# A change to a kernel

A Trainium2 kernel in raw Bass. Each change is traced through the code before it is run; then its result is given, and at the end why.

## The inputs

From the reference program:

~~~python
D_MODEL = 1024
BATCH = 1
SEQ = 256
DEPTH = 1
EPS = 1e-6
CONV_WIDTH = D_MODEL
CONV_K = 3
GDN_HEADS = 8
GDN_DK = 128
GDN_DV = 128
GDN_CONV_K = 4
GDN_CHUNK = 64
GDN_QK = GDN_HEADS * GDN_DK
GDN_VW = GDN_HEADS * GDN_DV
D_FF = 256 * ((8 * D_MODEL // 3 + 255) // 256)
FFN_CONV_K = 3
IN_SPLITS = (CONV_WIDTH, CONV_WIDTH, CONV_WIDTH, GDN_QK, GDN_QK, GDN_VW, GDN_VW, GDN_HEADS, GDN_HEADS, D_MODEL, D_MODEL)
IN_WIDTH = sum(IN_SPLITS)
ATT_GROUPS = ((128, 1), (512, 4), (2048, 16))
ATT_HEADS_PER_GROUP = 4
ATT_HEADS = ATT_HEADS_PER_GROUP * len(ATT_GROUPS)
ATT_HEAD_DIM = 128
ATT_BLOCK = 128
ATT_W = ATT_HEADS * ATT_HEAD_DIM
ATT_OUT_W = ATT_HEADS_PER_GROUP * ATT_HEAD_DIM
RET_HEADS = 4
RET_QK_DIM = D_MODEL // RET_HEADS
RET_V_DIM = 2 * D_MODEL // RET_HEADS
RET_QK_W = RET_HEADS * RET_QK_DIM
RET_V_W = RET_HEADS * RET_V_DIM
RET_CHUNK = 128
D_FF_2 = 4 * D_MODEL
IN_W = sum(IN_SPLITS_2)
_drawn_inputs = setup_inputs
def setup_inputs(seed=0):
    out = dict(first_inputs(seed))
    for name, value in second_inputs(seed + 1).items():
        if name != "x":
            out[name + "_2"] = value
    return out
def setup_inputs(seed=0):
    import zlib
    import numpy as np
    out = dict(_drawn_inputs(seed))
    spreads = {}
    factors = {'gdn_norm_g': 7.382,
     'norm_ffn_g': 3.359,
     'norm1_g_2': 3.732,
     'q_norm_g_2': 8.0,
     'k_norm_g_2': 8.0,
     'ret_gn_g_2': 21.916,
     'ret_gn_b_2': 21.526,
     'norm2_g_2': 11.662}
    for name, (base, spread) in spreads.items():
        noise = np.random.default_rng([zlib.crc32(name.encode()), seed]).standard_normal(out[name].shape)
        drawn = base * np.exp(spread * noise) if base else spread * noise
        out[name] = jnp.asarray(drawn.astype(out[name].dtype))
    for name, factor in factors.items():
        out[name] = (out[name] * factor).astype(out[name].dtype)
    return out
~~~

## The kernel

This version passes the check below. Parts that the changes do not touch are left out, as marked.

~~~python
from contextlib import ExitStack
import numpy as np
import concourse.bass as bass
from concourse import mybir
ALU = mybir.AluOpType
ACT = mybir.ActivationFunctionType
AX = mybir.AxisListType
F32 = mybir.dt.float32
F32R = mybir.dt.float32r
P = 128
D = 1024
S = 256
# ... lines 13 to 46 left out
SEQ = plan()
NB = len(SEQ)
AT = {key: n for n, key in enumerate(SEQ)}
# ... lines 50 to 91 left out
RING = [key for key in SEQ if key[0] not in ACCUM and not (key[0] == "pb" and key[1] % 2 == 0)]
# ... lines 93 to 97 left out
def schedule():
# ... lines 99 to 132 left out
        put(19 + l, "level", l)
    put(24, "lastlevel")
    put(24, "uw")
    put(25, "state", 0)
    put(26, "wstate", 1)
    put(27, "state", 1)
    put(28, "wstate", 2)
    put(29, "state", 2)
    put(29, "o", 0)
    put(30, "wstate", 3)
    put(31, "o", 1)
    for q in range(4):
        put(31 + q // 2, "osq", q)
        put(33 + q // 2, "onorm", q)
    for j in range(4):
        n = AT[("x", j)]
        put(n, "gatec", j)
        put(n + 1, "mixc", j)
        put(AT[("ga", j)], "sig", "ga", j)
        n = AT[("gb", j)]
        put(n + 1, "sig", "gb", j)
    for j in range(4):
        n = AT[("z", j)]
        put(n, "zg", j)
        put(AT[("wb", j)], "mix", j)
        put(AT[("wo", 2 + j // 2)], "res1", j)
    put(AT[("wb", 0)], "xres")
    put(AT[("wo", 3)] + 1, "norm", 1)
    for j in range(FF1):
        n = AT[("u1", j)]
        put(n, "conv3", j)
        put(n + 1, "gate1", j)
        put(n + 1, "ffn1", j)
        put(n + 2, "low1", j)
    for step, q, j in (("res2", 0, 8), ("sum2", 0, 8), ("res2", 1, 9), ("res2", 2, 10), ("wl", AT[("d1", 9)] + 3, 10),
                       ("sum2", 1, 10), ("sum2", 2, 10), ("res2", 3, 10), ("sum2", 3, 10)):
        put(AT[("d1", j)], step, q)
    put(AT[("d1", 10)] + 1, "norm", 2)
    for n in todo:
        todo[n].sort(key=lambda item: {"gate1": 0, "ffn1": 2}.get(item[0], 1))
    for kind in ("qa", "ka"):
        for j in range(6):
            n = AT[(kind, j)]
            put(n, "sqh", kind, j)
            put(n + 2, "rmsh", kind, j)
    put(AT[("ka", 0)], "x2")
    put(AT[("qa", 1)], "rtok")
    n = AT[("kr", 0)]
    for i in range(10):
        if i < 8:
            put(n + i, "att_s", i)
        if 1 <= i < 9:
            put(n + i, "att_t", i - 1)
        if i >= 2:
            put(n + i, "att_o", i - 2)
    n = AT[("vr", 2)]
    for h in range(RH):
        put(n + h, "ret_s", h)
    for i in range(8):
        put(AT[("gr", i)] + 1, "silur", i)
    n = AT[("gr", 3)]
    for i in range(10):
        if i < 8:
            put(n + i, "ret_b", i)
            put(n + i, "ret_o", i)
        if i >= 2:
            put(n + i, "ret_x", i - 2)
        if 1 <= i < 9:
            put(n + i, "ret_t", i - 1)
    for kind in ("ta", "tb"):
        for j in range(4):
            put(AT[(kind, j)], "sig", kind, j)
    put(AT[("pa", 1)], "ma")
    for j in range(4):
        put(AT[("pb", 2 * j + 1)], "mix2", j)
        put(AT[("w2", 2 + j // 2)], "res3", j)
    put(AT[("w2", 3)] + 1, "norm", 3)
    for j in range(16):
        put(AT[("u2", j)], "ffn2", j)
    for q in range(4):
# ... lines 213 to 219 stand in the diff
LOW_LATE = {n: [n + 3] for n in (AT[("d1", 8)], AT[("d1", 10)])}
for _n in (AT[("wo", 3)], AT[("w2", 3)]):
    LOW_LATE[_n - 1], LOW_LATE[_n] = [], [_n + 2, _n + 3]
LOW_LATE[AT[("d1", 9)]] = []
ORDER = [item for n in range(-1, NB) for item in TODO[n]]
OWN = {"gatec": ("x",), "conv3": ("u1",)}
SIG = {a: i for i, a in enumerate([o[1] for o in ORDER if o[0] == "sig"])}
SILU = {a: i for i, a in enumerate([o[1] for o in ORDER if o[0] == "silu"])}
CONV, TAPS = {}, {}
_n = 0
for _step, _a in ORDER:
    if _step in ("tap4", "gatec", "conv3"):
        _a = OWN.get(_step, ()) + _a
        CONV[_a] = len(CONV)
        _n += 6 if _step == "tap4" else 4
        TAPS[_a] = _n
CONV_KEY = {i: a for a, i in CONV.items()}
HEADN = {a: i for i, (_, a) in enumerate([o for o in ORDER if o[0] in ("hsq", "onorm", "rmsh")])}
SEMS = """
ab abT aba aqz abh abl abv abw am ao as at bag bs bst cum cv  dec dr dt eg ev f1 f1h f2 f2h fp fq2 fs  g2z g3
gc gg gs gtok h h0 half hln hsum  kk lt m2 m20 m2h ma mask mc md mm ms ms0 mx mx0 mxh nl nm nsum o oa oah oc
og ogh on onr or orh out pa_ par pb_ pc pe pn pt qd qk r1 r2 r3 raw0 raw1 raw2 raw3 rawh rb rd res4 rg ri rl ro row rr rs rsp rt rtT
rtk rtp ry s0 sc sg silu sp sq sqh sqp sqr sr ss ss0 ssa st t0c tap tb tk tok tsa uw uwp vb nrw nrh nr r2c rb2 rh vn warm wh wh0 wl wl0 xq ws x0 x0h
x1 x1h x2 x3 x3h xT xTb xb xbh xres ya yah zp zs
""".split()
def program(nc, wts, par_d, x_d, abw_d, sums_d, mask_d, md_d, dr_d, out_d):
    with ExitStack() as ctx:
        def sb(name, shape, dt=F32, own=None):
            return (own or ctx).enter_context(nc.sbuf_tensor(name, shape, dt))
        sem = {name: ctx.enter_context(nc.semaphore("s_" + name)) for name in SEMS}
        with ExitStack() as own:
            wl = sb("wl", [P, SLOTS, 16, P], F32R, own)
        raw = sb("raw", [P, SLOTS, 16, P])
        wh = sb("wh", [P, SLOTS, 16, P], F32R)
        head = sb("head", [P, 8 + KT * S])
        gmix, xT = head[:, 0:8], head[:, 8:].rearrange("p (k s) -> p k s", k=KT)
        par = sb("par", [P, NPAR])
        rb, rfin, lnt = sb("rb", [P, S]), sb("rfin", [P, S]), sb("lnt", [P, S])
        y = [sb(f"y{i}", [P, 2, S]) for i in range(2)]
        acc = [sb(f"acc{i}", [P, 2, S]) for i in range(2)]
        e = [sb(f"e{i}", [P, 2, S]) for i in range(2)]
        t2 = [sb(f"t2{i}", [P, 2, S]) for i in range(2)]
        sq = [sb(f"sq{i}", [P, 2, S]) for i in range(2)]
        onesr = sb("onesr", [P, P], F32R)
        ss = [sb(f"ss{i}", [P, 2, S]) for i in range(2)]
        small = sb("small", [P, 40])
        rtok = sb("rtok", [P, 2])
        Yh, Yl = sb("Yh", [P, KT, S], F32R), sb("Yl", [P, KT, S], F32R)
        with ExitStack() as own:
            Xh, Xl = sb("Xh", [P, KT, S], F32R, own), sb("Xl", [P, KT, S], F32R, own)
        xf = sb("xf", [P, 4096])
        dr = xf[:, 2048:3072].rearrange("p (h i) -> p h i", h=4)
        md = xf[:, 3072:3840].rearrange("p (g i) -> p g i", g=3)
        ST = [xf[:, a:a + 384] for a in (0, 384, 1024, 1408)]
        with ExitStack() as own:
            ga_ = sb("gdn", [P, 8, KT, S], F32, own)
        with ExitStack() as own:
            sb("below", [P, 4, KT, S], F32, own)
            abh, abl = sb("abh", [P, KT, 64], F32R, own), sb("abl", [P, KT, 64], F32R, own)
        with ExitStack() as own:
            sb("under", [P, 3 * KT * S], F32, own)
            identr, negc = sb("identr", [P, P], F32R, own), sb("negc", [P, CHUNK], F32R, own)
            R2 = sb("R2", [P, 2, CHUNK], F32R, own)
            selw = sb("selw", [P, H1, P], F32R, own)
        with ExitStack() as own:
            Zh, Zl = sb("Zh", [P, KT, S], F32R, own), sb("Zl", [P, KT, S], F32R, own)
        sc = sb("mix2", [P, 16384])
        with ExitStack() as own:
            cg, bg = sb("cg", [P, 2, S], F32, own), sb("bg", [P, 2, S], F32, own)
            abt, R = sb("abt", [64, S], F32, own), sb("R", [P, S], F32R, own)
            gtok = sb("gtok", [P, 2, P], F32, own)
            NR = sb("NR", [P, S], F32R, own)
        Oh, Ol = sb("Oh", [P, 4, S], F32R), sb("Ol", [P, 4, S], F32R)
        def full(i):
            return ga_[:, i]
        def tiles(i):
            return ga_[:, i].rearrange("p h (t m) -> p h t m", t=2)
        qn, kn, vv, qd, DT, LT, AQ = (full(i) for i in (0, 1, 2, 4, 5, 6, 7))
        SI, KD, VB, TI, KBE, U, WT, OT = (tiles(0), tiles(1), tiles(2), tiles(3), tiles(5), tiles(6), tiles(3), full(5))
        sgb, xres = full(0), full(3)
# ... lines 300 to 338 left out
        psA = [psP[i // 2][:, i % 2] for i in range(6)]
# ... lines 340 to 354 left out
        def ring(key):
            return psA[3] if key == ("qa", 2) else psS[GRP[key] % 2]
# ... lines 357 to 371 left out
            sp.dma_start(head[:, 8 + 4 * S:], x_d[:, 8 + 4 * S:]).then_inc(sem["xTb"], 16)
            sp.dma_start(raw[:, 0, 8:16], wts[0][:, 8:16]).then_inc(sem["raw0"], 16)
            def load(n):
                if n >= SLOTS:
                    sp.wait_ge(sem["mm"], n - SLOTS + 1)
                sp.dma_start(raw[:, n % SLOTS], wts[n]).then_inc(sem[f"raw{n % SLOTS}"], 16)
            load(1)
            sp.dma_start(par[:], par_d).then_inc(sem["par"], 16)
            load(2)
            sp.dma_start(abw, abw_d).then_inc(sem["abw"], 16)
            for n in range(3, NB):
                load(n)
                if n == 3:
                    sp.wait_ge(sem["ss"], 1)
                    sp.wait_ge(sem["x0"], KT)
                    sp.dma_start(sums, sums_d).then_inc(sem["gc"], 16)
                if n == AT[("x", 2)]:
                    sp.dma_start(mask, mask_d).then_inc(sem["mask"], 16)
                if n == AT[("wb", 2)]:
                    sp.wait_ge(sem["vn"], 6)
                    sp.dma_start(xres, x_d[:, 8:].rearrange("p (k s) -> p k s", k=KT)).then_inc(sem["xres"], 16)
                if n == AT[("ka", 0)]:
                    sp.wait_ge(sem["mm"], AT[("d1", 10)] + 1)
                    sp.dma_start(xf[:, 2048:3072], dr_d).then_inc(sem["dr"], 16)
                    sp.dma_start(xf[:, 3072:3840], md_d).then_inc(sem["md"], 16)
            for q in range(4):
                sp.wait_ge(sem["res4"], q + 1)
                sp.dma_start(pair(out_d, q), pair(xT, q)).then_inc(sem["out"], 16)
            sp.wait_ge(sem["out"], 64)
        @block.tensor
        def _(pe):
            OPER = {}
            for kind in COL1:
                OPER[kind] = (Xh, Xl, "x0", lambda k: k + 1)
            OPER["ga"] = OPER["gb"] = OPER["x"]
            OPER["wa"] = (Yh, Yl, "ya", lambda k: k // 2 + 1)
            OPER["wb"] = (Yh, Yl, "og", lambda k: k // 2 + 1)
            OPER["wo"] = (Xh, Xl, "mx", lambda k: k // 2 + 1)
            OPER["u1"] = (Yh, Yl, "x1", lambda k: k + 1)
            for kind in COL2:
                OPER[kind] = (Yh, Yl, "xb", lambda k: k + 1)
            OPER["w2"] = (Yh, Yl, "m2", lambda k: k // 2 + 1)
            OPER["u2"] = (Xh, Xl, "x3", lambda k: k + 1)
            def operand(kind, k):
                if kind == "d1":
                    h, l = ((Xh, Xl), (Zh, Zl), (Xh, Xl))[k // 8]
                    return h, l, k % 8, "f1", k + 1
                if kind == "d2":
                    h, l = ((Yh, Yl), (Zh, Zl))[k // 8 % 2]
                    return h, l, k % 8, "f2", k // 2 + 1
                if kind == "pa":
                    return Oh, Ol, k, "oa", 8
                if kind == "pb":
                    h, l = ((Zh, Zl), (Xh, Xl))[k // 8]
                    return h, l, k % 8, "or", 2 * (k // 4) + 2
                h, l, s, v = OPER[kind]
                return h, l, k, s, v(k)
            def begin(n, prs, bank, steps_at):
                passes = ((wh, Xh), (wh, Xl), (wl, Xh))
                if n:
                    pe.wait_ge(sem["wh"], n + 1)
                    if n == 2:
                        pe.wait_ge(sem["ev"], 1)
                for half, (w_high, w_low) in enumerate((("wh0", "wl0"), ("wh", "wl")) if n == 0 else (("wh", "wl"),)):
                    if n == 0:
                        pe.wait_ge(sem[w_high], 1)
                    for i, (w, x) in enumerate(passes):
                        if i == 2:
                            pe.wait_ge(sem[w_low], n + 1 if n else 1)
                        for p in range(8 * half, 8 * half + 8) if n == 0 else range(16):
                            k, c = prs[p]
                            if n == 0 and i < 2 and c % 2 == 0:
                                pe.wait_ge(sem[("x0h", "x0")[i]], k + 1)
                            if i == 1 and p in steps_at:
                                step, a = steps_at[p]
                                steps[step](*a)
                            mm = pe.matmul(bank[:, p % 2], w[:, n, p, :], x[:, k, :], start=(p == 0 and i == 0),
                                           stop=(p >= 14 and i == 2), skip_group_check=True)
                return mm
            def pause(n):
# ... lines 452 to 458 stand in the diff
                          for part in (((b,) for b in range(2)) if step == "level" else ((),))]
                at = [16 * (i + 1) // (len(beside) + 1) for i in range(len(beside))]
                if beside and any(step in ("rows", "kk") for step, a in beside):
                    at = [{"kk": 8, "tok": 14}.get(step, (2, 5, 9, 13)[a[0] % 4] if step == "rows" else 15)
                          for step, a in beside]
                if beside and beside[0][0] == "norm":
                    at[0] = 5 if beside[0][1][0] else 10
                if n > 2:
                    pe.wait_ge(sem["wl"], n + 1)
                key = (kind, j)
                fresh = True
                if key in RING or kind == "pb":
                    fresh = not (kind == "pb" and j % 2)
                    if key == ("qa", 2):
                        pe.wait_ge(sem["r2"], 4)
                    elif fresh and GRP[key] >= 2:
                        pe.wait_ge(sem["ev"], GRP[key] - 1)
                if kind == "pa":
                    pe.wait_ge(sem["rt"], 8)
                if j == 0 and kind in ("wo", "d1", "w2", "d2"):
                    pe.wait_ge(*{"wo": (sem["og"], 4), "d1": (sem["r1"], 4), "w2": (sem["ma"], 4),
                                 "d2": (sem["r3"], 4)}[kind])
                _, prs = pairs(kind, j)
                if n < 3:
                    mm = begin(n, prs, ring(key), dict(zip(at, beside)))
                    mm.then_inc(sem["mm"], 1)
                    return
                if n in PAUSE:
                    pause(n)
                seen = set()
                begun = set()
                for p, (k, c) in enumerate(prs):
                    for (step, a), place in zip(beside, at):
                        if place == p:
                            steps[step](*a)
                    h, l, kk_, s, v = operand(kind, k)
                    if k not in seen:
                        pe.wait_ge(sem[s], v)
                        seen.add(k)
                    if kind in ("va", "vr"):
                        if p % 2:
                            continue
                        w = [t[:, n % SLOTS].rearrange("p a b -> p (a b)")[:, p * P:(p + 2) * P] for t in (wh, wl)]
                        for t in range(2):
                            o = ring(key)[:, t]
                            for i, (a, b) in enumerate(((h, w[0]), (l, w[0]), (h, w[1]))):
                                mm = pe.matmul(o, a[:, kk_, t * P:(t + 1) * P], b,
                                               start=(p == 0 and t == 0 and i == 0), stop=(p == 14 and i == 2),
                                               skip_group_check=True)
                        continue
                    if kind in ACCUM:
                        bank, half = psA[c // 2], c % 2
                    else:
                        bank, half = ring(key), p % 2
                    first = k == 0 and c % 2 == 0 if kind in ACCUM else fresh and p == 0
                    last = {"wo": k == KT - 1, "d1": k == FF1 - 1, "w2": k == KT - 1, "d2": k == 31, "pa": k == 3,
                            "pb": j % 2 == 1 and p >= 14}.get(kind, p >= 14)
                    for i, (a, b) in enumerate(((wh, h), (wh, l), (wl, h))):
                        mm = pe.matmul(bank[:, half], a[:, n % SLOTS, p, :], b[:, kk_, :], start=(first and i == 0),
                                       stop=(last and i == 2), skip_group_check=True)
                    if EARLY.get((kind, j)) == p:
                        mm.then_inc(sem["half"], 1)
                mm.then_inc(sem["mm"], 1)
            def norm(i):
                pe.wait_ge(sem["ss"], i + 1)
                if i == 2:
                    pe.wait_ge(sem["ssa"], 7)
                if i:
                    pe.wait_ge(sem["rb"], i)
                else:
                    pe.wait_ge(sem["par"], 16)
                for g in range(2 if i == 2 else 1):
                    for half in range(2):
                        mm = pe.matmul(psA[5][:, g], ones, ss[g][:, half], start=(half == 0), stop=(half == 1),
                                       skip_group_check=True)
                mm.then_inc(sem["nsum"], 1)
            def ab_mm():
                pe.wait_ge(sem["abl"], 1)
                for k in range(KT):
                    for i, (a, b) in enumerate(((abh, Xh), (abh, Xl), (abl, Xh))):
# ... lines 539 to 575 left out
            def colsum2(i):
                pe.wait_ge(sem["sq"], i + 1)
                pe.wait_ge(sem["onr"], 1)
                pe.matmul(psA[i % 2][:], onesr[:], pair(Zh, i % 4), start=True, stop=False)
                pe.matmul(psA[i % 2][:], onesr[:], pair(Zl, i % 4), start=False, stop=True).then_inc(sem["hsum"], 1)
# ... lines 581 to 814 left out
        def _(act):
# ... lines 816 to 833 left out
            def x0():
                exp_ln()
                for half, (x_there, w_there, done) in enumerate((("xT", "rawh", "wh0"), ("xTb", "raw0", "wh"))):
                    act.wait_ge(sem[x_there], 16)
                    for k in range(4 * half, 4 * half + 4):
                        high(Xh[:, k], xT[:, k], gmix[:, k:k + 1], "x0h")
                    act.wait_ge(sem[w_there], 16)
                    pairs_ = slice(8 * half, 8 * half + 8)
# ... lines 842 to 1112 left out
            for n in range(-1, NB):
                if n == -1:
                    x0()
                    xsq((0, 1))
                    for m in range(1, 3):
# ... lines 1118 to 1120 left out
                        else:
# ... lines 1122 to 1125 left out
                            act.activation(onesr[:], ones, ACT.Copy).then_inc(sem["onr"], 1)
# ... lines 1127 to 1135 left out
        def _(dve):
# ... lines 1137 to 1148 left out
            def take(n):
                key = kind, j = SEQ[n]
# ... lines 1151 to 1153 left out
                ps = ring(key)[:]
                if kind in YKINDS:
# ... lines 1156 to 1159 left out
                    before = SEQ[n - 2] if n >= 2 else None
# ... lines 1161 to 1206 left out
            def x0():
                dve.memset(t2[0][:], 0.0).then_inc(sem["warm"], 1)
                dve.memset(gtok[:], 0.0).then_inc(sem["g2z"], 1)
                for half, (w_there, done) in enumerate((("wh0", "wl0"), ("wh", "wl"))):
                    for k in range(4 * half, 4 * half + 4):
# ... lines 1212 to 1214 left out
                    pairs_ = slice(8 * half, 8 * half + 8)
# ... lines 1216 to 1372 left out
            def complete(kind, j):
                if j % 2:
                    dve.wait_ge(sem["mm"], AT[(kind, 2 + j // 2)] + 1)
                else:
                    dve.wait_ge(sem["half"], HALF[(kind, 2 + j // 2)])
# ... lines 1378 to 1384 left out
            def res2(j):
                if j in (1, 2):
                    dve.wait_ge(sem["half"], HALF[("d1", 8 + j)])
# ... lines 1388 to 1617 left out
def blocks(matrix, name):
    w = matrix.reshape(matrix.shape[0] // P, P, matrix.shape[1] // P, P)
    at = [(n, pairs(*key)[1]) for n, key in enumerate(SEQ) if pairs(*key)[0] == name]
# ... lines 1621 to 1694 left out
~~~

## The check

Each version is built for the chip and then run in the instruction-level simulator with its race detector on. The run must end, and the outputs must be finite and agree with the reference within bounds. A version can fail by a data race, a semaphore race, a deadlock, NaN or inf, wrong values, a read of memory that it has not written, or a refusal by the build. The simulator fills memory that was never written with NaN and refuses most reads of bytes that still belong to an earlier tile. The race detector takes semaphore waits and drains, with what follows from them, as order. Queue order serves between TensorE's matmuls and transposes, except in the row-tile case below; on another engine it does not order a compute instruction's write after an earlier compute instruction's read, whatever the distance. It also counts as data races, when nothing orders them, two engines on one PSUM bank and 32-partition quadrant, reads included; two matmuls from different row tiles of one tiling mode into one bank and quadrant; and two Pool instructions in which different Q7 cores both read or both write the same 16 partitions, the cores being counted from each operand's start partition. A wait on an engine's compute instruction covers its earlier compute instructions. Most reads of SBUF or PSUM bytes last written under another tensor's name are refused, padding included.

## Change 1, to the kernel above

~~~diff
--- before.py
+++ after.py
@@ -213,7 +213,7 @@
         put(AT[("d2", 12 + q)], "res4", q)
     return todo
 TODO = schedule()
-PAUSE = {36: "drain", 50: "half", 51: "half", 52: "half", 115: "half", 129: "half", 130: "half", 147: "half", 148: "half", 149: "half"}
+PAUSE = {6: "half", 12: "half", 15: "half", 18: "half", 21: "half", 36: "drain", 50: "half", 51: "half", 52: "half", 115: "half", 129: "half", 130: "half", 147: "half", 148: "half", 149: "half"}
 LASTS = (AT[("wo", 3)], AT[("d1", 10)], AT[("w2", 3)])
 AHEAD = {n + 1 for n in LASTS}
 HIGH_LATE = {AT[("wo", 2)], AT[("wo", 3)], AT[("d1", 9)], AT[("d1", 10)], AT[("w2", 2)], AT[("w2", 3)]}
@@ -452,7 +452,7 @@
                 if PAUSE[n] == "drain":
                     pe.wait_ge(sem["mm"], n)
                 elif PAUSE[n] == "half":
-                    pe.matmul(psA[4][:, 0, 0:64], onesr[:], onesr[:, 0:64], start=True, stop=True)
+                    pe.matmul((psA[4] if n > 32 else ring(SEQ[n]))[:, 1, 0:64], onesr[:], onesr[:, 0:64], start=True, stop=True)
             def stream(n):
                 kind, j = SEQ[n]
                 beside = [(step, a + part) for step, a in TODO[n - 1] if step in steps
~~~

### Trace

1. The diff, in order.
   - `PAUSE` gains keys 6, 12, 15, 18 and 21, all "half". The old keys stay as they were.
   - The "half" dummy matmul now writes `(psA[4] if n > 32 else ring(SEQ[n]))[:, 1, 0:64]`. It touches one PSUM bank, reads `onesr`, and has no semaphore.

2. Old keys. For 50, 51, 52, 115, 129, 130, 147, 148 and 149, `n > 32` keeps `psA[4]`, but the half moves from 0 to 1, so columns 256..319 are written instead of 0..63. The bank is unchanged. Is a live partial sum at risk there? `start=True` clears the bits of the whole 2 KiB bank in either form, so the clearing is unchanged, but the overwritten data differ. `psA[4]` holds accumulators c = 8 and 9 for ACCUM kinds; D is 8 tiles, so their outputs c = 0..7 lie in `psA[0..3]`. Other users such as the attention steps have their lines left out. Half 0 of this bank was already overwritten at these points, and a two-half result there would have been damaged before. A result living only in half 1 is not visible in the printed code. Key 36 takes the "drain" branch and issues no matmul.

3. Which bank do the new keys take? `ring` gives `psS[GRP[key] % 2]`, or `psA[3]` only for ("qa", 2), a second-layer kind. Keys 6 to 21 fall in the first projection section: `wo`, `d1`, `w2`, `d2`, `pa` and `pb` come much later. They are therefore RING keys with a `GRP` entry. The listing of `SEQ` itself is left out.

4. Is the bank free when the dummy writes it? In `stream(6)` the order is `wait_ge(sem["wl"], 7)`, then `elif fresh and GRP[key] >= 2: pe.wait_ge(sem["ev"], GRP[key] - 1)`, then `if n in PAUSE: pause(n)`. With all early blocks in RING, GRP is 6 and the wait is ev >= 5: groups 0..4 are evacuated, including group 4, the previous holder of `psS[0]`. Group 5 may still be read, but it is in `psS[1]`. For 15, ev >= 14 covers group 13 on the same bank; for 21, ev >= 20 covers 19. The block's own first matmul writes the same bank with only the operand wait on `x0` added, and that says nothing about evacuation. So the dummy rests on the same `ev` wait.

5. Does the dummy's value enter the sum? It sets bits on columns 256..319. Then p = 0, i = 0 runs with `first = fresh and p == 0`, so `start=True` on half 0. The Trainium skill's PSUM page says such a matmul clears the bits over the whole 2 KiB bank on the quadrants written; 128 output partitions mean all four. At p = 1, half 1 is written with `start=False` on clear bits and overwrites all 256 columns. Later p accumulate. Side steps sit at `16 * (i + 1) // (len(beside) + 1)` or at fixed places from 2 up, so none separates the dummy from p = 0. Matmuls complete in program order, which keeps the dummy ahead.

6. Is `onesr` written before block 6 reads it? The pause has no wait on `onr`, unlike `colsum2`. ScalarE writes it by `act.activation(onesr[:], ones, ACT.Copy)` inside the `for m in range(1, 3)` loop under `n == -1`. PE has wl >= 7. VectorE makes `wl` from `wh`, as its `x0` shows with pairs ("wh0", "wl0"), ("wh", "wl"). ScalarE makes `wh`, and block 6's high part comes after blocks 1 and 2 were prepared in the `n == -1` branch. Hence wl >= 7 implies the wh increment for block 6, which covers ScalarE's earlier `onesr` write. The exact lines for block 6 are left out, but a counter shared with `x0` points to the same engine. No printed line rewrites `onesr`.

7. Legality. The stationary operand is F32R [128,128], the moving one F32R [128,64], the output [128,64] fp32 inside one bank: start byte 1024, end 1280 of 2048. `ring(key)[:, t]` with [P, S] outputs shows that the bank has a [P, 2, S] shape, so the index is valid.

8. Counts. The dummy increments nothing, so `mm`, `half` and `ev` keep their values. Loads wait on `mm` of whole blocks, and each of those increments still sits on the block's last matmul. No wait was added, so no cycle can form.

9. Weighing. The riskiest accesses are the read of `onesr` at n = 6, closed by `pe.wait_ge(sem["wl"], n + 1)` through ScalarE's order, and the write into the ring bank, closed by the `ev` wait just before it and by the later `start=True`. The half 1 move at the later keys is a smaller doubt. The forecast is that the version passes.

Verdict before the run: it passes the check (chance of passing: 88 in 100).

### Result

The version passed the check. It also gave the right result on a Trainium2 chip.

## Why change 1 passed

A near version failed with a data race:

~~~text
PsumBankConflict: PSUM bank conflict (core 0): PE WRITE(psP1) and the earlier DVE READ(psP1) both use PSUM bank 5, partitions 0-31, and nothing orders them: the earlier instruction is DVE instruction #178 and engine PE is only synchronized with DVE instructions through #172.
Prior Instruction I-13525 : DVE TensorTensor out=[dt.float32@gdn_set+16128:[[16384, 64], [128, 2], [1, 64]]] in=[dt.float32@psP1_set+512:[[1024, 64], [128, 2], [1, 64]], dt.float32@gdn_set+12032:[[16384, 64], [128, 2], [1, 64]]] op=AluOpType.mult  update:S[s_lt]++1
[cut]
~~~

From that version to this one:

~~~diff
--- before.py
+++ after.py
@@ -214,5 +214,5 @@
     return todo
 TODO = schedule()
-PAUSE = {15: "half", 18: "half", 20: "half", 21: "half", 36: "drain", 50: "half", 51: "half", 52: "half", 115: "half", 129: "half", 130: "half", 147: "half", 148: "half", 149: "half"}
+PAUSE = {6: "half", 12: "half", 15: "half", 18: "half", 21: "half", 36: "drain", 50: "half", 51: "half", 52: "half", 115: "half", 129: "half", 130: "half", 147: "half", 148: "half", 149: "half"}
 LASTS = (AT[("wo", 3)], AT[("d1", 10)], AT[("w2", 3)])
 AHEAD = {n + 1 for n in LASTS}
@@ -453,5 +453,5 @@
                     pe.wait_ge(sem["mm"], n)
                 elif PAUSE[n] == "half":
-                    pe.matmul(psA[4 if n > 32 else 3][:, 1, 0:64], onesr[:], onesr[:, 0:64], start=True, stop=True)
+                    pe.matmul((psA[4] if n > 32 else ring(SEQ[n]))[:, 1, 0:64], onesr[:], onesr[:, 0:64], start=True, stop=True)
             def stream(n):
                 kind, j = SEQ[n]
~~~

The easiest place to break is the PSUM bank that an added early dummy matmul writes. The near version used `psA[4 if n > 32 else 3]`, so its early pauses wrote `psA[3]`, that is `psP[1][:, 1]`. The message shows VectorE reading `psP1_set+512`, the second half of `psP1`, for instruction #178, which increments `s_lt`. PE was synchronized only through #172. A read by the side computation was therefore still open in that bank, and nothing in the pause waits for it. Which pause key collided is not printed.

This version takes `ring(SEQ[n])` when n is at most 32. That is the bank the block itself is about to fill, and in `stream` the line `pe.wait_ge(sem["ev"], GRP[key] - 1)` stands before `if n in PAUSE`. The dummy thus relies on the same evacuation wait as the block's first matmul.

Its value is harmless too. The first real matmul has `start=True`, which by the Trainium skill's PSUM page clears the bits of the whole 2 KiB bank in the written quadrants. The p = 1 matmul then overwrites half 1, dummy columns 256 to 319 included.

The collision rule is in both the message and that page: two engines must not use one bank and quadrant unordered.

The trace in hindsight. The forecast was right. Step 4 decided it, with step 5 closing the value question; the near version's failure confirms that the choice of bank was the real risk. Recounted: GRP 6, 15 and 21 give `ev` waits of 5, 14 and 20, and the dummy covers bytes 1024 to 1279 of the bank. Steps 3 and 4 assumed that blocks 6 to 21 are ring blocks with GRP equal to n, since those lines are left out. Step 6 inferred the order of the `onesr` write from unprinted lines for block 6. Step 2 left open what may live in half 1 of `psA[4]`. The pass shows no fault from any of these in the simulator, and the separate chip run gave the right result.

To carry over. When a dummy matmul is added to pace TensorE, check which waits already stand before it for the exact PSUM bank it writes, and that the next real group restarts that bank with `start=True`.
